# A change to a kernel

A Trainium2 kernel in raw Bass. Each change is traced through the code before it is run; then its result is given, and at the end why.

## The inputs

From the reference program:

~~~python
D_MODEL = 2048
BATCH = 1
SEQ = 256
DEPTH = 2
HEAD_DIM = 128
ATTN_WIDTH = D_MODEL // 2
N_Q_HEADS = ATTN_WIDTH // HEAD_DIM
N_KV_HEADS = max(1, N_Q_HEADS // 4)
GQA_GROUP = N_Q_HEADS // N_KV_HEADS
KV_WIDTH = N_KV_HEADS * HEAD_DIM
WINDOW = 128
BLOCK = 128
GMLP_WIDTH = D_MODEL - ATTN_WIDTH
GMLP_HEAD_DIM = 128
N_GMLP_HEADS = GMLP_WIDTH // GMLP_HEAD_DIM
CHUNK = 128
IN_WIDTH = ATTN_WIDTH + 2 * KV_WIDTH + 2 * GMLP_WIDTH
D_FF = 5632
CONV_WIDTH = 3
ROPE_THETA = 10000.0
EPS = 1e-6
MASK_VALUE = -1e30
DEPTH_2 = 1
CTX_LEN = 256
GRID_W = 64
N_MOD = 6
D_MIX = D_MODEL
HY_W = D_MIX // 2
HY_GROUPS = 8
HY_ORDER = 2
HY_PROJ = (HY_ORDER + 1) * HY_W
HY_CONV = 3
HY_POS_EMB = 33
HY_FILT_H = 64
HY_TARGET = 1e-2
HY_FAST = 0.3
HY_SLOW = 1.5
SSD_W = D_MIX - HY_W
SSD_HEADDIM = 64
SSD_HEADS = SSD_W // SSD_HEADDIM
SSD_GROUPS = 2
SSD_HPG = SSD_HEADS // SSD_GROUPS
SSD_STATE = 128
SSD_CONV = 3
SSD_CHUNK = 128
SSD_XBC = SSD_W + 2 * SSD_GROUPS * SSD_STATE
def setup_inputs(seed=0):
    out = dict(first_inputs(seed))
    for name, value in second_inputs(seed + 1).items():
        if name != "x":
            out[name + "_2"] = value
    return out
def setup_inputs(seed=0):
    import zlib
    import numpy as np
    out = dict(_drawn_inputs(seed))
    spreads = {}
    factors = {'norm1_g': 3.058,
     'q_norm_g': 8.0,
     'k_norm_g': 8.0,
     'sink': 8.0,
     'sgu_ln_g': 8.0,
     'sgu_ln_b': 8.0,
     'b_s': 7.067,
     'attn_out_g': 5.664,
     'sgu_out_g': 5.943,
     'norm2_g': 5.311,
     'conv_b': 8.0,
     'ctx_2': 6.403,
     'c_ctx_2': 8.0,
     'norm1_w_2': 11.172,
     'hy_conv_b_2': 37.171,
     'filt_freq_2': 2.672,
     'hy_norm_w_2': 56.856,
     'ssd_conv_b_2': 64.0,
     'ssd_d_2': 64.0,
     'ssd_norm_w_2': 56.0,
     'norm2_w_2': 11.215}
    for name, (base, spread) in spreads.items():
        noise = np.random.default_rng([zlib.crc32(name.encode()), seed]).standard_normal(out[name].shape)
        drawn = base * np.exp(spread * noise) if base else spread * noise
        out[name] = jnp.asarray(drawn.astype(out[name].dtype))
    for name, factor in factors.items():
        out[name] = (out[name] * factor).astype(out[name].dtype)
    return out
~~~

## The kernel

This version passes the check below. Parts that the changes do not touch are left out, as marked.

~~~python
import math
import numpy as np
D, TOK, TT, P = 2048, 256, 2, 128
KT = D // P
CH = 512
NS = 4
HD, NQ, NKV = 128, 8, 2
DFF = 5632
FT = DFF // P
NPAIR = DFF // CH
EPS = 1e-6
HYW = SSW = 1024
HY_EMB, HY_HID = 33, 64
NH, PH = 16, 64
SEG = 64
DFF2 = 8192
def shape_constants():
# ... lines 18 to 43 left out
    for name, m in (("dft", [np.cos(ang), np.sin(ang)]), ("idft", [np.cos(ang).T / TOK, np.sin(ang).T / TOK])):
        c[name] = np.stack([v.astype(f32).reshape(TT, P, TOK).transpose(1, 0, 2) for v in m], 1).copy()
    return c
def program(nc, t, out):
    import concourse.bass as bass
    from concourse import mybir
    F32, F32R = mybir.dt.float32, mybir.dt.float32r
    ALU, ACT = mybir.AluOpType, mybir.ActivationFunctionType
    X_AXIS = mybir.AxisListType.X
    ds = bass.ds
    base = [(nc.sbuf_base + 31) // 32 * 32]
    def sb(name, shape, dtype=F32, at=None):
        size = 4 * int(np.prod(shape[1:]))
        if at is None:
            at = base[0]
            base[0] = at + (size + 31) // 32 * 32
        return nc.alloc_sbuf_tensor_at(name, shape, dtype, offset=at), at
    def sbt(name, shape, dtype=F32, at=None):
        return sb(name, shape, dtype, at)[0]
    x_sb = sbt("x_sb", [P, TT, D])
    raw, lo, hi, at_raw, at_hi = [], [], [], [], []
    for s in range(NS):
        r, at = sb(f"w_raw{s}", [P, 4, CH])
        raw.append(r)
        at_raw.append(at)
        lo.append(sbt(f"w_lo{s}", [P, 4, CH], F32R, at))
        r, at = sb(f"w_hi{s}", [P, 4, CH], F32R)
        hi.append(r)
        at_hi.append(at)
    ident = sbt("ident_sb", [P, P])
    cos, at_cos = sb("cos_sb", [P, TT, 64])
    sin = sbt("sin_sb", [P, TT, 2, 64])
    band, at_band = sb("band_sb", [P, TT, TOK])
    one = sbt("one", [P, 1])
    table, at_table = sb("table", [P, 408])
    staged = sbt("staged", [P, 5, P])
    mod = sbt("mod", [P, 96, 2])
    b_ada = sbt("b_ada_sb", [P, 96])
    silu_c = sbt("silu_c", [P, 2, KT])
    st = lambda n, k: sbt(n, [P, k])
    x_parts, x_ss, x_rstd = sbt("x_parts", [P, TT, 4]), st("x_ss", TT), st("x_rstd", TT)
    nhalf = st("nhalf", 16)
    head_ss, head_rstd = st("head_ss", 20), st("head_rstd", 20)
    q_rstd = [head_rstd[:, 12 * g:12 * g + 8].rearrange("p (t h) -> p t h", t=TT) for g in range(2)]
    k_rstd = head_rstd[:, 8:12].rearrange("p (t h) -> p t h", t=TT)
    sink = st("sink_sb", NQ)
    row_max, neg_max, sink_less = (sbt(n, [P, 2, TT, 4]) for n in ("row_max", "neg_max", "sink_less"))
    sums, sink_exp, r_den = (sbt(n, [P, 2, TT, 4]) for n in ("sums", "sink_exp", "r_den"))
    ln_stats = sbt("ln_stats", [P, TT, 2, 6])
    ln_mv = sbt("ln_mv", [P, TT, 2])
    ln_var, ln_rstd = st("ln_var", TT), st("ln_rstd", TT)
    half_ss = sbt("half_ss", [P, 2, TT, 2])
    half_sum = sbt("half_sum", [P, 2, TT])
    half_rstd = sbt("half_rstd", [P, 2, TT])
    table2 = sbt("table2", [P, 192])
    scale2 = sbt("scale2", [P, 3, KT])
    c_parts, c_ss, c_rstd = sbt("c_parts", [P, TT, 4]), st("c_ss", TT), st("c_rstd", TT)
    dt_b = sbt("dt_b", [P, 32], at=at_band + 1280)
    a_log = sbt("a_log", [P, 32], at=at_band + 1408)
    d_res = sbt("d_res", [P, NH], at=at_band + 1792)
# ... lines 104 to 111 stand in the diff
        nonlocal a
        r = sbt(name, shape, dtype, a)
        a += 4 * int(np.prod(shape[1:]))
        return r
    at_qk = a
    qk = ar("qk", [P, TT, 10, HD])
    attn = sbt("attn", [P, TT, 1024], at=at_qk)
    v_sb = ar("v_sb", [P, TT, NKV * HD])
    at_gv = a
    gv = ar("gv", [P, TT, 1024])
    gu = ar("gu", [P, TT, 1024])
    at_rope = a
    rope_c = ar("rope_c", [P, 2, TT, 2, 64])
    rope_s = ar("rope_s", [P, 2, TT, 2, 64])
    at_roped = a
    roped = ar("roped", [P, TT, 10, HD])
    at_qkT = a
    qkT = ar("qkT", [P, 10, TOK])
    gated = sbt("gated", [P, TT, 1024], at=at_qkT)
    at_s0 = a
    s0 = ar("scores0", [P, TT, 4, TOK])
    scores = [s0, sbt("scores1", [P, TT, 4, TOK], at=at_roped)]
    squares = sbt("squares", [P, TT, 4, HD], at=at_s0)
    ws_raw = sbt("ws_raw", [P, 8, P], at=at_s0)
    gqk = sbt("gqk", [P, 2, 2, 64], at=at_s0 + 6144)
    at_pT = a
    pT = ar("pT", [P, TT, 4, TT, P])
    rope_t = sbt("rope_t", [P, 2, TT, 4, 64], at=at_pT)
    at_ln = a
    ln_g = ar("ln_g", [P, 1024])
    ln_b = ar("ln_b", [P, 1024])
    wsT = ar("wsT", [P, 8, P])
    assert a <= U + 88 * KB
    junk_first = sbt("junk_first", [P, CH], at=at_roped)
    junk_attn = sbt("junk_attn", [P, CH], at=at_rope)
    junk_o = sbt("junk_o", [P, CH], at=at_ln + 4096)
    junk_down = [sbt("junk_down0", [P, CH], at=U + 110 * KB), sbt("junk_down1", [P, CH], at=U + 32 * KB)]
    n1_h = [sbt("n1_h0", [P, 12, TOK], F32R, U + 88 * KB), sbt("n1_h1", [P, 4, TOK], F32R, U)]
    n1_l = [sbt("n1_l0", [P, 12, TOK], F32R, U + 100 * KB), sbt("n1_l1", [P, 4, TOK], F32R, U + 4 * KB)]
    mix_h = [sbt("mix_h0", [P, 8, TOK], F32R, at_s0), sbt("mix_h1", [P, 8, TOK], F32R, U + 88 * KB)]
    mix_l = [sbt("mix_l0", [P, 8, TOK], F32R, at_pT), sbt("mix_l1", [P, 8, TOK], F32R, U + 96 * KB)]
    def n1_high(kt):
        return n1_h[kt // 12][:, kt % 12]
    def n1_low(kt):
        return n1_l[kt // 12][:, kt % 12]
    def mix_high(kt):
        return mix_h[kt // 8][:, kt % 8]
    def mix_low_(kt):
        return mix_l[kt // 8][:, kt % 8]
    def n2_high(kt):
        return in_h[:, kt]
    def n2_low(kt):
        return in_l[:, kt]
    ah = sbt("ah", [P, FT, TOK], F32R, at=U)
    a = U + 4 * FT * TOK
    at_a = a
    act = ar("act", [P, FT, TOK])
    al = sbt("al", [P, FT, TOK], F32R, at=at_a)
    y = [ar(f"y{i}", [P, TT, CH]) for i in range(2)]
    cv = [ar(f"conv{i}", [P, 4, TOK]) for i in range(2)]
    a = U + 112 * KB
    at_sum0 = a
    at_junk2 = a + 4 * CH
# ... lines 175 to 181 stand in the diff
    diag = sbt("diag", [P, TT, P], at=at(88))
    x_n = sbt("x_n", [P, TT, D], at=at(88))
    ctx_first = sbt("ctx_first", [P, TT, D], at=at_gv)
    ada_sum = [sbt("ada_sum0", [P, CH], at=at_sum0), sbt("ada_sum1", [P, CH], at=at_junk2)]
    cond_rows = sbt("cond_rows", [P, 2, P], at=at_sum0)
    ada_last = [sbt(f"ada_last{i}", [P, CH], at=at(60 + 2 * i)) for i in range(2)]
    ctx_sb = sbt("ctx_sb", [P, TT, D], at=at(88))
    yB = [sbt(f"yB{i}", [P, TT, CH], at=at(32 + 4 * i)) for i in range(2)]
    cvB = [sbt(f"cvB{i}", [P, 4, TOK], at=at(40 + 4 * i)) for i in range(2)]
    yC = [sbt(f"yC{i}", [P, TT, CH], at=at(32 + 4 * i)) for i in range(2)]
    cvC = [sbt(f"cvC{i}", [P, 4, TOK], at=at(40 + 4 * i)) for i in range(2)]
    hy = [sbt(f"hy{i}", [P, TT, HYW], at=at(64 + 8 * i)) for i in range(3)]
    xs = [sbt(f"xs_{n}", [P, TT, SSW], at=at(88 + 8 * i)) for i, n in enumerate(("x", "ctx"))]
    zg = sbt("zg", [P, TT, SSW], at=at(96))
    states = sbt("states", [P, 2, SSW], at=at(104))
    bcT = sbt("bcT", [P, 4, TOK], at=at(48))
    b_ctx = sbt("b_ctx", [P, TT, TOK], at=at(52))
    dtn = [sbt(f"dt_{n}", [P, 4, 32], at=at(54 + i / 2)) for i, n in enumerate(
        ("raw", "abs", "exp", "w", "w2", "series", "relu", "dt", "da", "cum", "wc"))]
    dt_raw, dt_abs, dt_exp, dt_w, dt_w2, dt_q, dt_relu, dt_v, dt_da, dt_cum, dt_wc = dtn
    dt_T = sbt("dt_T", [32, 2, TOK], at=at(48))
    xw = [sbt(f"xw{i}", [P, TT, SSW], at=at(72 + 8 * i)) for i in range(2)]
    xdt = [sbt(f"xdt{i}", [P, TT, SSW], at=at(32 + 8 * i)) for i in range(2)]
    off_t = [sbt(f"off_t{i}", [P, CH], at=at(60 + 2 * i)) for i in range(2)]
    dlh = [sbt(f"dlh{i}", [P, 2, 3 * P], at=at(3 * i)) for i in range(2)]
    decays = [sbt(f"decays{i}", [P, 2, 3 * P], at=at(6 + 3 * i)) for i in range(2)]
    cbm = sbt("cbm", [P, 2, 2, 3 * P], at=at(12))
    FC = 256
    flt_h0, flt_q, flt_sum, flt_dif = (sbt(n, [P, TT, FC], at=at(80 + 2 * i)) for i, n in enumerate(("flt_h0", "flt_q", "flt_sum", "flt_dif")))
    flt_decay = sbt("flt_decay", [P, TT, FC], at=at(104))
    flt_w = sbt("flt_w", [HY_HID, 2, FC], at=at(106))
    flt_b = [sbt(f"flt_b{i}", [P, FC], at=at((108, 111)[i])) for i in range(2)]
    flt_r = sbt("flt_r", [P, FC], at=at(110))
    Yf = [[sbt(f"Yf{c}{i}", [P, TT, CH], at=at(32 + 8 * c + 4 * i)) for i in range(2)] for c in range(2)]
    Yt = [sbt(f"Yt{i}", [P, TT, CH], at=at(48 + 4 * i)) for i in range(2)]
    hy_sq = sbt("hy_sq", [P, TT, HYW], at=at(0))
    feats = sbt("feats_sb", [HY_EMB, TOK], at=at(104))
    hdn_a, hdn_n = sbt("hdn_a", [HY_HID, TOK], at=at(105)), sbt("hdn_n", [HY_HID, TOK], at=at(106))
    hdn = [sbt("hdn0", [HY_HID, TOK], at=at(107)), sbt("hdn1", [HY_HID, TOK], at=at(109))]
    g_rows = [sbt(f"g_rows{i}", [P, D], at=at(104)) for i in range(2)]
    g_diags = [sbt(f"g_diag{i}", [P, 4, P], at=(at_junk2, at_sum0)[i]) for i in range(2)]
    g_diag = g_diags[0]
    hid_h = sbt("hid_h", [P, KT, TOK], F32R, at(32))
    hid_l = sbt("hid_l", [P, KT, TOK], F32R, at(48))
    n2_f = sbt("n2_f", [P, KT, TOK], at=at(32))
    y2 = [sbt(f"y2_{i}", [P, TT, CH], at=at(88 + 4 * i)) for i in range(2)]
    res_t = [sbt(f"res_t{i}", [P, TT, CH], at=at(80 + 4 * i)) for i in range(2)]
    f_norm = sbt("f_norm", [P, D], at=at(64))
    x_g = sbt("x_g", [P, TT, 3 * CH], at=at(0))
    y_sum = [sbt(f"y_sum{i}", [P, TT, CH], at=at((96, 100, 72, 76)[i])) for i in range(4)]
    junk2 = sbt("junk2", [P, CH], at=at_junk2)
    fdft = sbt("fdft_sb", [P, 2, TT, P], at=at_junk2)
    masks = sbt("masks_sb", [P, 5, P], at=at_cos)
    fw1 = sbt("fw1", [HY_EMB, HY_HID], at=at_band + 1024)
# ... lines 236 to 266 left out
    idft_in, fnorm_in, x_up = sem("idft_in"), sem("fnorm_in"), sem("x_up")
    dft_in, flt_in, flt_taps, k_made, k_stored, k_in = (sem(n) for n in ("dft_in", "flt_in", "flt_taps", "k_made", "k_stored", "k_in0"))
    k_in = [k_in, sem("k_in1")]
    mt_used, y_done = sem("mt_used"), sem("y_done")
# ... lines 271 to 351 left out
    def product_place(l, stage, c, n):
        return place(PRODUCT_AT[l, stage, c, n])
    def later_place(l, stage, c, n, ahead):
        count, last = {"in": (4, 7), "o": (16, 1), "dn": (DN, 4)}[stage]
        c, n = c + (n + ahead) // count, (n + ahead) % count
        if c == last:
            l, stage, c = {"in": (l, "o", 0), "o": (l, "up", 0), "dn": (l + 1, "in", 0)}[stage]
        return product_place(l, stage, c, n)
    def up_place(off, rb, what):
        pos = off + (UP_ORDER.index(what) if what in UP_ORDER else UP_L + UP_ORDER.index(f"p{int(what[1:]) - 8}"))
        return pos % NS, rb + pos // NS
    def val(engine, v):
        return v if isinstance(v, int) else engine.snap(v)
    def up_iterations(engine, l, pair):
        pair(0, None, UP_AT[l] % NS, UP_AT[l] // NS + 1, l * ADA_LAYER + ADA_SINGLE // 4, 2, None)
        at0 = UP_AT[l] + UP_L
        with engine.Fori(0, (NPAIR - 1) // 2) as jj:
            j = engine.snap(jj * 2 + 1)
            rb = engine.snap(jj * (2 * UP_L // NS) + (at0 // NS + 1))
            i = engine.snap(jj + (l * ADA_LAYER + ADA_UP // 4))
            pair(j, engine.snap(jj * 2), at0 % NS, rb, i, 0, engine.snap(jj + (l * ADA_LAYER + ADA_UP // 4 - 1)))
            pair(engine.snap(jj * 2 + 2), j, at0 % NS + UP_L, rb, i, 2, None)
    def rows(w, r0, n, c0, width=CH):
        return w[ds(r0, n * P), ds(c0, width)].rearrange("(k p) n -> p k n", p=P)
    w_in2 = t["w_in"].rearrange("l r n -> (l r) n")
    w_o2 = t["w_o"].rearrange("l r n -> (l r) n")
    w_up2 = t["w_up"].rearrange("l r n -> (l r) n")
    w_dn2 = t["w_down"].rearrange("l r n -> (l r) n")
    w_ada2 = t["w_ada_2"][0]
    def layer_rows(name, l, n):
        return t[name][ds(l, 1)].rearrange("o (r p) -> (o r) p", p=P)
    W_X, W_H, W_Z = 3 * HYW, 0, 3 * HYW + SSW + 512 + 32
    CHUNKS = [(W_X, 24, CH), (W_X + CH, 28, CH), (W_X + 2 * CH, 32, 256), (W_X + 3 * CH, None, 32)]
    CHUNKS += [(W_H + c * CH, 4 * c, 0) for c in range(6)] + [(W_Z + c * CH, None, 0) for c in range(2)]
    DT = 3
    SHARED = 4
    FIRST = [0, 4, 8, 12] + [13 + 5 * c for c in range(8)]
    OUT0 = FIRST[-1] + 5
    OUT = [(0, 2), (0, 3), (1, 2), (1, 3), (0, 0), (0, 1), (1, 0), (1, 1)] + [(c, k) for c in (2, 3) for k in range(4)]
    OUT_FIRST = [min(n for n in range(16) if OUT[n][0] == c) for c in range(4)]
    OUT_LAST = [max(n for n in range(16) if OUT[n][0] == c) for c in range(4)]
    MLP0 = OUT0 + 16
    MLP_ORDER = []
    for n in range(32):
        MLP_ORDER.append(f"p{n}")
        if n % 6 == 2 and n < 24:
            MLP_ORDER.append(f"a{n // 6}")
    MLP_L = len(MLP_ORDER)
    MLP_ADA = {6 * k + 1 + h: (k, h) for k in range(4) for h in range(2)}
    MLP_TOTAL, MLP_MOD, MLP_DIAG, MLP_SPREAD, MLP_ROWS = 22, 23, 24, 25, 26
    assert MLP_L % NS == 0
    def mlp_at(what):
        return MLP0 + MLP_ORDER.index(what)
    def mlp_product(n):
# ... lines 406 to 412 stand in the diff
    def pieces_of(j):
        return [(FIRST[j] + i, q) for i, q in enumerate([0] if j == DT else range(4) if j < SHARED else (0, 1, None, 2, 3))]
    def ring(n, q=0):
        return n % NS, q * (MLP_L // NS) + (R2 + n // NS)
    def numbered(names, first):
        return {n: (i % 2, first + i // 2) for i, n in enumerate(names)}
    HY_CH = range(SHARED, SHARED + 6)
    conv_jobs = [(n, s) for n in range(3) for s in "xc"] + [(n, "x") for n in HY_CH]
    tiles_of = lambda job: 2 if job == (2, "c") else 4
    def back_units(job):
        return 0 if job == (2, "x") else 1 if job == (2, "c") else 2
    FLT_A = [-4, -1, 2, 4, 6, 8, 10, 12]
    FLT_B = [-3, 0, 3, 5, 7, 9, 11, 13]
    order = ["tab", "tab2", "f1", "f2"] + [("ctx", i) for i in range(8)]
    order += [("nm", 0)] + [("x", i) for i in range(6)] + [("nm", 1), ("x", 6), ("x", 7), ("nm", 2)]
    NM_AHEAD = {("F", 0, "c"): 3, ("B", 0, "c"): 4, ("F", 1, "c"): 5, ("B", 1, "c"): 6, ("F", 2, "x"): 7}
    for n in list(range(3)) + list(HY_CH):
        streams = "xc" if n < 3 else "x"
        for way, units in (("F", lambda s: tiles_of((n, s)) // 2), ("B", lambda s: back_units((n, s)))):
            for s in streams:
                if (way, n, s) in NM_AHEAD:
                    order.append(("nm", NM_AHEAD[way, n, s]))
                order += [(way, n, s, u) for u in range(units(s))]
    order += [("E", h, d) for h in range(NH) for d in range(2)]
    order += [("g", i) for i in range(4)]
    order += [("z", 1, i) for i in range(TT)] + [("ssd", i) for i in range(4)] + [("z", 2, i) for i in range(TT)]
    order += [("hy", i) for i in range(4)] + [("n2", i) for i in range(8)]
    UNITS = numbered(order, UL + 2)
    assert len(order) % 2 == 0
    MLP_U = UL + 2 + len(order) // 2
    uses = [[], []]
    for n in range(SHARED):
        uses[0].append(("in", n, "c"))
        uses[1].append(("in", n, "x"))
    for n in range(SHARED, 12):
        uses[n % 2].append(("in", n, "x"))
    for g in range(2):
        uses[g].append(("y", g))
    Z_PAIRS = [(0, 1), (2, 0), (1, 2), (0, 1)]
    for z, pairs in enumerate(Z_PAIRS):
        for m, p in enumerate(pairs):
            if p < 2:
                uses[p].append(("Z", z, m))
    for c in range(4):
        uses[c % 2].append(("out", c))
    USES = {u: (p, counts[p] + i) for p in range(2) for i, u in enumerate(uses[p])}
    MLP_A = [counts[p] + len(uses[p]) for p in range(2)]
    side_uses = [[], []]
    for b in range(2):
        for s in range(8):
            side_uses[b] += [("h", s), ("dft", s)]
        side_uses[b] += (["cum"], ["dt"])[b] + [("state", d) for d in range(2)] + ([("ada", ADA_BLOCK), ("ada", ADA_BLOCK + 1)], [])[b] + ["CB"] + [("off", g, i) for g in range(2) for i in range(TT)]
        side_uses[b] += [("conv", o, c) for o in range(2) for c in range(2)]
        side_uses[b] += (["root"], [])[b]
# ... lines 467 to 496 left out
    def _(sp):
# ... lines 498 to 590 left out
                        ada_load(n)
        def piece2(n, src):
            s, r = ring(n)
            piece(src, s, r)
        for k in range(2):
            piece2(k, rows(w_in_b, k * CH, 4, CHUNKS[0][0]))
        sp.dma_start(dt_b[:], t["dt_bias_2"].rearrange("o d h -> o (d h)").to_broadcast([P, 32])).then_inc(params2, 16)
        sp.dma_start(a_log[:], t["a_log_2"].rearrange("o d h -> o (d h)").to_broadcast([P, 32])).then_inc(params2, 16)
        sp.dma_start(d_res[:], t["ssd_d_2"].to_broadcast([P, NH])).then_inc(params2, 16)
        def filter_load(s):
            o, ch = s // 4, slice(s % 4 * FC, (s % 4 + 1) * FC)
            sp.wait_ge(flt_taps, s)
            w3 = t["filt_w3_2"][0].rearrange("k (o d n) -> k o d n", o=2, d=2)
            sp.dma_start(flt_w[:], w3[:, o, :, ch]).then_inc(flt_in, 16)
            sp.dma_start(flt_decay[:], t["decay"][:, :, ch]).then_inc(flt_in, 16)
            sp.dma_start(flt_b[s % 2][:], t["hy_bias_2"][:, o, ch].to_broadcast([P, FC])).then_inc(flt_in, 16)
        def filter_store(s):
            sp.wait_ge(k_made, s + 1)
            sp.dma_start(k_store[s, :, 0], flt_sum[:]).then_inc(k_stored, 16)
            sp.dma_start(k_store[s, :, 1], flt_dif[:]).then_inc(k_stored, 16)
        def filter_moves(n):
            for s in range(8):
                if n == max(3, FLT_A[s] + 5) and s < 7:
                    filter_load(s + 1)
                if n == max(3, FLT_B[s] + 5):
                    filter_store(s)
        sp.wait_ge(sin_s, 2)
        filter_load(0)
        for j, (col, _, _) in enumerate(CHUNKS):
            if j == DT:
                s, r = ring(FIRST[j])
                for h in range(2):
                    sp.wait_ge(w_free[s][h], r)
                    sp.dma_start(dt_view(raw[s], h), w_in_b[h * D // 2:(h + 1) * D // 2, col:col + 32].rearrange("(k p) n -> p k n", p=P)).then_inc(w_loaded[s][h], 16)
                filter_moves(FIRST[j])
                continue
            for n, s in pieces_of(j):
                if n < 2:
                    continue
                if s is None:
                    i, k = ADA2[n]
                    piece2(n, rows(w_ada2, k * CH, 4, i * CH))
                else:
                    piece2(n, rows(w_in_b, s * CH, 4, col))
                filter_moves(n)
        def out_piece(n):
            c, k = OUT[n]
            piece2(OUT0 + n, rows(w_out_b, k * CH, 4, c * CH))
        for n in range(2):
            out_piece(n)
        for n in (2, 3):
            for h in range(2):
                sp.wait_ge(w_free[ring(OUT0 + n)[0]][h], ring(OUT0 + n)[1])
        sp.wait_ge(k_stored, 16 * 16)
        for o in range(2):
# ... lines 646 to 653 stand in the diff
            out_piece(n)
            if n == 8:
                sp.dma_start(f_norm[:], t["final_norm_w_2"].rearrange("(o n) -> o n", o=1).to_broadcast([P, D])).then_inc(fnorm_in, 16)
        with sp.Fori(0, 4) as q:
            r = sp.snap(q * (MLP_L // NS) + R2)
            for m, what in enumerate(MLP_ORDER):
                n = int(what[1:])
                c, k = n // NS % 4, n % NS
                if what[0] == "a":
                    src = rows(w_ada2, n * CH, 4, q * CH + ADA_GATE * CH)
                elif n < 16:
                    src = rows(w1_b, k * CH, 4, q * D + c * CH)
                else:
                    src = rows(w2_b, q * D + k * CH, 4, c * CH)
                piece(src, (MLP0 + m) % NS, r + (MLP0 + m) // NS)
        for i, c in ((0, 3), (0, 0), (0, 1), (0, 2), (1, 3), (1, 2)):
            sp.wait_ge(*(((final_a, c + 1) if i == 0 and c < 3 else (final_s, (1 if i == 0 else 5 - c)))))
            src = x_sb[:, i, c * CH:(c + 1) * CH] if c == 3 else x_g[:, i, c * CH:(c + 1) * CH]
            sp.dma_start(out[0, i * P:(i + 1) * P, c * CH:(c + 1) * CH], src).then_inc(stored, 16)
        sp.wait_ge(stored, 16 * 8)
    @block.gpsimd
    def _(pool):
        def root(k, dst, src, width):
            pool.wait_ge(stat, k)
            nc.gpsimd.tensor_tensor(dst, src, nhalf[:, 0:width], ALU.pow).then_inc(rstd, 1)
        nc.gpsimd.memset(nhalf[:], -0.5)
        nc.gpsimd.memset(one[:], 1.0)
        pool.drain()
        pool.sem_inc(one_s, 1)
        for l in range(2):
            s8 = l * 8
            root(s8 + 1, x_rstd[:], x_ss[:], TT)
            root(s8 + 2, head_rstd[:, 8:12], head_ss[:, 8:12], 4)
            root(s8 + 3, head_rstd[:, 0:8], head_ss[:, 0:8], 8)
            root(s8 + 4, head_rstd[:, 12:20], head_ss[:, 12:20], 8)
            root(s8 + 5, ln_rstd[:], ln_var[:], TT)
            root(s8 + 6, half_rstd[:, 0], half_sum[:, 0], TT)
            root(s8 + 7, half_rstd[:, 1], half_sum[:, 1], TT)
            root(s8 + 8, x_rstd[:], x_ss[:], TT)
        root(17, c_rstd[:], c_ss[:], TT)
        root(18, x_rstd[:], x_ss[:], TT)
        root(19, rstd2[:, 0, 0:4], ss2[:, 0, 0:4], 4)
        root(20, rstd2[:, 1], ss2[:, 1], 16)
        root(21, x_rstd[:], x_ss[:], TT)
        for i in range(TT):
            root(22 + i, x_rstd[:, i:i + 1], x_ss[:, i:i + 1], 1)
    @block.scalar
    def _(act_):
        def split_hi(s, r, n=4):
            for h in range(2):
                ks = slice(2 * h, min(2 * h + 2, n))
                act_.wait_ge(w_loaded[s][h], r * 16)
                nc.scalar.activation(hi[s][:, ks], raw[s][:, ks], ACT.Copy).then_inc(w_hi[s][h], 1)
        def gained_hi(l, u0, n, col, dst):
            for i in range(n // 2):
# ... lines 709 to 953 left out
        def split_hi2(n, q=0):
            s, r = ring(n, q)
            for h in range(2):
                act_.wait_ge(w_loaded[s][h], r * 16)
                v = (lambda w: dt_view(w, h)) if n == FIRST[DT] else lambda w: w[:, 2 * h:2 * h + 2]
                nc.scalar.activation(v(hi[s]), v(raw[s]), ACT.Copy).then_inc(w_hi[s][h], 1)
# ... lines 960 to 985 left out
        whole_features([("x", i) for i in range(8)], in_f, in_h)
        for j in range(12):
# ... lines 988 to 1027 left out
            for st_ in ("xc" if j < SHARED else "x"):
                p, k = USES["in", j, st_]
                for i in range(TT):
# ... lines 1031 to 1033 left out
                    else:
                        cols = 256 if (j, st_) == (2, "c") else CH
                        a = nc.scalar.activation(conv_buffers(j, st_)[0][:, i, 0:cols], acc[p][i][:, 0:cols], ACT.Copy)
                a.then_inc(acc_free[p], 1)
        for g in range(2):
            with act_.Fori(0, 4) as hp:
                for m in range(2):
                    h = act_.snap(hp * 2 + (8 * g + m))
                    for d in range(2):
                        b, k = UNITS["E", 0, d]
                        if d == 0:
                            act_.wait_ge(mt_used, h + 1)
# ... lines 1046 to 1064 left out
        for name, kt0, col in (("ssd", 8, V_SSD), ("hy", 0, V_HY)):
# ... lines 1066 to 1068 left out
            for i in range(4):
                b, k = UNITS[name, i]
                act_.wait_ge(t_full[b], k)
                for f in range(2):
                    kt = 2 * i + f
                    a = nc.scalar.activation(in_h[:, kt0 + kt], tb[b][:, f * TOK:(f + 1) * TOK], ACT.Copy, scale=table2[:, col + kt:col + kt + 1])
# ... lines 1075 to 1095 left out
        for i in range(8):
            act_.wait_ge(n2_s, i + 1)
            for kt in (2 * i, 2 * i + 1):
                a = nc.scalar.activation(in_h[:, kt], n2_f[:, kt], ACT.Identity, bias=mod[:, 48 + kt, 0:1])
            a.then_inc(part2_hi, 1)
        def hidden(q, last):
            kq = q * 4 if last else act_.snap(q * 4)
            for n in range(32):
                if not (last and n >= 30):
                    s, r = ring(mlp_product(n + 2), q)
                    for h in range(2):
                        act_.wait_ge(w_loaded[s][h], r * 16)
                        nc.scalar.activation(hi[s][:, 2 * h:2 * h + 2], raw[s][:, 2 * h:2 * h + 2], ACT.Copy).then_inc(w_hi[s][h], 1)
# ... lines 1109 to 1140 left out
    def _(dve):
        def split_lo(s, r, n=4):
            for h in range(2):
                ks = slice(2 * h, min(2 * h + 2, n))
                dve.wait_ge(w_hi[s][h], r)
                nc.vector.tensor_tensor(lo[s][:, ks], raw[s][:, ks], hi[s][:, ks].bitcast(F32), ALU.subtract).then_inc(w_lo[s][h], 1)
# ... lines 1147 to 1163 left out
        def modulate(i, both):
            dve.wait_ge(ada_post, i + 1)
            if both:
# ... lines 1167 to 1203 left out
        def block_scales(which):
# ... lines 1205 to 1207 left out
            for m in which:
                kt, c, v = ((16, 0, V_N1), (16, 1, V_N1), (64, 0, V_N2))[m]
                nc.vector.scalar_tensor_tensor(scale2[:, m], mod[:, kt:kt + KT, c], 1.0, table2[:, v:v + KT], ALU.add, ALU.mult)
# ... lines 1211 to 1525 left out
        def split_lo2(n):
            s, r = ring(n)
            for h in range(2):
                dve.wait_ge(w_hi[s][h], r)
                v = (lambda w: dt_view(w, h)) if n == FIRST[DT] else lambda w: w[:, 2 * h:2 * h + 2]
                nc.vector.tensor_tensor(v(lo[s]), v(raw[s]), v(hi[s]).bitcast(F32), ALU.subtract).then_inc(w_lo[s][h], 1)
# ... lines 1532 to 1592 left out
        def per_head(x):
            return x.unsqueeze(3).to_broadcast([P, TT, NH, PH])
# ... lines 1595 to 1641 left out
        for i in range(8):
# ... lines 1643 to 1647 left out
            nc.vector.tensor_tensor(in_l[:, two], in_f[:, two], in_h[:, two].bitcast(F32), ALU.subtract).then_inc(part2_lo, 1)
        dve.sem_inc(mt_used, 2)
# ... lines 1650 to 1652 left out
        for j in range(12):
            for n, s in pieces_of(j):
# ... lines 1655 to 1685 left out
                if (j, s) == (SHARED + 1, 3):
# ... lines 1687 to 1689 left out
                    for d in range(2):
                        nc.vector.tensor_tensor(by_head(xw[d]), by_head(xs[1]), per_head(dt_wc[:, 0:2, d * NH:(d + 1) * NH]), ALU.mult).then_inc(xw_s, 1)
                if (j, s) == (11, 1):
                    b, k = UNITS["B", 9, "x", 1]
                    dve.wait_ge(t_free[b], k + 1)
                    for d in range(2):
                        nc.vector.tensor_tensor(by_head(xdt[d]), by_head(xs[0]), per_head(dt_v[:, 0:2, d * NH:(d + 1) * NH]), ALU.mult)
                    nc.vector.tensor_tensor(by_head(xs[0]), by_head(xs[0]),
                                            d_res[:].unsqueeze(1).to_broadcast([P, TT, NH]).unsqueeze(3).to_broadcast([P, TT, NH, PH]), ALU.mult)
# ... lines 1699 to 1712 left out
        def head_steps(h, m):
            step = lambda i, d: dt_da[:, i, ds(h + d * NH, 1)]
# ... lines 1715 to 1724 left out
        for g in range(2):
# ... lines 1726 to 1731 left out
            if g == 1:
                head_steps(NH - 1, 1)
                head_products(NH - 2, g, 0)
                head_products(NH - 1, g, 1)
        for g in range(2):
            for i in range(TT):
                ch = slice(g * CH, (g + 1) * CH)
                for d in range(2):
                    dve.wait_ge(side_full[d], SIDE[d]["off", g, i] + 1)
                    nc.vector.tensor_tensor(off_t[d][:].rearrange("p (h w) -> p h w", w=PH), side[d][:].rearrange("p (h w) -> p h w", w=PH),
                                            dt_cum[:, i, d * NH + 8 * g:d * NH + 8 * g + 8].unsqueeze(2).to_broadcast([P, 8, PH]), ALU.mult).then_inc(side_free[d], 1)
# ... lines 1743 to 1746 left out
                dve.wait_ge(y_done, g + 1)
# ... lines 1748 to 1779 left out
        def mix_low(m):
            name, kt0, col = (("ssd", 8, V_SSD), ("hy", 0, V_HY))[m]
            for i in range(4):
                b, _ = UNITS[name, i]
                dve.wait_ge(part2_hi, 16 + 4 * m + i + 1)
                for f in range(2):
                    kt = 2 * i + f
                    a = nc.vector.scalar_tensor_tensor(in_l[:, kt0 + kt], tb[b][:, f * TOK:(f + 1) * TOK], table2[:, col + kt:col + kt + 1],
                                                       in_h[:, kt0 + kt].bitcast(F32), ALU.mult, ALU.subtract)
# ... lines 1789 to 1816 left out
        def gated_add(g, p, c, banks, free):
            ch = slice(c * CH, (c + 1) * CH)
            for i in range(TT):
                a = nc.vector.tensor_tensor(res_t[p][:, i], banks[i][:], g_rows[g][:, ch], ALU.mult)
# ... lines 1821 to 1833 left out
        def block_n2_low(i):
            dve.wait_ge(part2_hi, 24 + i + 1)
            for kt in (2 * i, 2 * i + 1):
                a = nc.vector.scalar_tensor_tensor(in_l[:, kt], n2_f[:, kt], mod[:, 48 + kt, 0:1], in_h[:, kt].bitcast(F32), ALU.add, ALU.subtract)
# ... lines 1838 to 1848 left out
        def hidden(q, last):
            hq = 8 * q if last else dve.snap(q * 8)
            for n in range(32):
                if not (last and n >= 30):
                    s, r = ring(mlp_product(n + 2), q)
                    for h in range(2):
                        ks = slice(2 * h, 2 * h + 2)
                        dve.wait_ge(w_hi[s][h], r)
                        nc.vector.tensor_tensor(lo[s][:, ks], raw[s][:, ks], hi[s][:, ks].bitcast(F32), ALU.subtract).then_inc(w_lo[s][h], 1)
# ... lines 1858 to 1864 left out
                if n % NS == 3:
# ... lines 1866 to 1869 left out
                    if n >= 16:
                        banks, free = sum_banks[SUM_AT[c]], sum_free[SUM_AT[c]]
                        if last and c < 3:
                            gated_add(1, p, c, banks, free)
                        elif last:
                            continue
                        else:
                            for i in range(TT):
                                a = nc.vector.tensor_tensor(y_sum[c][:, i], y_sum[c][:, i], banks[i][:], ALU.add)
# ... lines 1879 to 1930 left out
    def _(pe):
        def product(p, s, r, high, low, k0, first, final):
            for k in range(4):
# ... lines 1934 to 1936 left out
                for i in range(TT):
                    tok = slice(i * P, (i + 1) * P)
                    nc.tensor.matmul(acc[p][i][:], high(kt)[:, tok], hi[s][:, k], start=(kt == first), stop=False)
                    nc.tensor.matmul(acc[p][i][:], high(kt)[:, tok], lo[s][:, k], start=False, stop=False)
                    last = nc.tensor.matmul(acc[p][i][:], low(kt)[:, tok], hi[s][:, k], start=False, stop=(kt == final))
                if k % 2 == 1:
                    last.then_inc(w_free[s][k // 2], 1)
        def ada_total(i, both):
            pe.wait_ge(ada_mod, i + 1)
            pe.wait_ge(ada_sums, i + 1)
            n = 2 if both else 1
# ... lines 1948 to 1992 left out
        for l in range(2):
# ... lines 1994 to 2041 left out
            for c in range(7):
                p = take_acc("in", c)
                for s in range(NS):
                    if c == 0:
                        chunk_ready(l, U_N1, s)
                    product(p, *product_place(l, "in", c, s), n1_high, n1_low, 4 * s, 0, KT - 1)
# ... lines 2048 to 2093 left out
            for n, (c, k) in enumerate(O_SEQ):
# ... lines 2095 to 2100 left out
                product(ACC[l, "o", c][0], *product_place(l, "o", 0, n), mix_high, mix_low_, 4 * k, 0, KT - 1)
# ... lines 2102 to 2120 left out
            def up_pair(j, before, off, rb, i, q0, total):
                def up_product(n):
                    product((vp, gp)[n // 4], *up_place(off, rb, f"p{n}"), n2_high, n2_low, 4 * (n % 4), 0, KT - 1)
# ... lines 2124 to 2145 left out
                    if c == 0:
                        pe.wait_ge(al_s, l * DN + i + 1)
                    k = DN_KT[i] if c == 0 else i
                    first, final = (4 * DN_KT[0], 4 * DN_KT[-1] + 3) if c == 0 else (0, FT - 1)
                    product(p, *product_place(l, "dn", c, i), lambda kt: ah[:, kt], lambda kt: al[:, kt], 4 * k, first, final)
                    if (c, i) == (0, 0):
                        turn_chunk(NPAIR - 1, 1)
                    if (c, i) == (1, 1):
                        if l == 0:
                            turn_tables(1)
                        else:
                            pe.wait_ge(staged2, 16 * 12)
                            turn2("tab", [staged[:, 0]])
                            turn2("tab2", [staged[:, 1]])
                    if l == 0 and c > 0 and i == 2:
                        added("dn", c - 1)
                        turn_x(1, U_N1, c - 1)
                    if (l, c) == (1, 2) and i in (3, 6):
                        b = fill(f"f{i // 3}")
                        if i == 3:
                            pe.wait_ge(filt_in, 16 * 7)
                            last = nc.tensor.matmul(tb[b][0:HY_HID, 0:TOK], fw1[:], feats[:], start=True, stop=True)
                        else:
                            pe.wait_ge(sin_s, 1)
                            last = nc.tensor.matmul(tb[b][0:HY_HID, 0:TOK], fw2[:], hdn[0][:], start=True, stop=True)
                        last.then_inc(t_full[b], 1)
                    if (c, i) in DN_TOTAL:
                        total = l * ADA_LAYER + DN_TOTAL[c, i]
                        ada_total(total, total < ADA_BOTH)
                    if l == 1 and c == 3 and 6 <= i <= 9:
                        pe.wait_ge(ctx_n, 2)
                        for u in (2 * (i - 6), 2 * (i - 6) + 1):
                            turn2(("ctx", u), [ctx_sb[:, j, kt * P:(kt + 1) * P] for kt in (2 * u, 2 * u + 1) for j in range(TT)])
        def product2(n, k0, streams, q=0, first=0, final=KT - 1, frees=True):
            s, r = ring(n, q)
            for h in range(2):
                pe.wait_ge(w_lo[s][h], r)
                wh, wl = hi[s][:, 2 * h:2 * h + 2], lo[s][:, 2 * h:2 * h + 2]
                for banks, h_, l_, cols in streams:
                    for k in range(2):
                        kt = k0 + 2 * h + k
                        for i in range(TT):
                            tok = slice(i * P, (i + 1) * P)
                            o = banks[i][:, 0:cols]
                            nc.tensor.matmul(o, h_[:, kt, tok], wh[:, k, 0:cols], start=(kt == first), stop=False)
                            nc.tensor.matmul(o, h_[:, kt, tok], wl[:, k, 0:cols], start=False, stop=False)
                            last = nc.tensor.matmul(o, l_[:, kt, tok], wh[:, k, 0:cols], start=False, stop=(kt == final))
                if frees:
                    last.then_inc(w_free[s][h], 1)
        def product_features(n, k0, banks, q):
            s, r = ring(n, q)
            for k in range(4):
                kt, h = k0 + k, k // 2
                if k % 2 == 0:
# ... lines 2200 to 2213 stand in the diff
            s, r = ring(n)
            for h in range(2):
                pe.wait_ge(w_lo[s][h], r)
                wh, wl = dt_view(hi[s], h), dt_view(lo[s], h)
                for banks, h_, l_, done in streams:
                    o = banks[0][0:32, 0:TOK]
                    for k in range(KT // 2):
                        kt = KT // 2 * h + k
                        nc.tensor.matmul(o, wh[:, k], h_[:, kt], start=(kt == 0), stop=False)
                        nc.tensor.matmul(o, wl[:, k], h_[:, kt], start=False, stop=False)
                        last = nc.tensor.matmul(o, wh[:, k], l_[:, kt], start=False, stop=(kt == KT - 1))
                    if done is not None and h == 1:
                        last.then_inc(done, 1)
                last.then_inc(w_free[s][h], 1)
        def turn_dt():
            for s in "xc":
                read(("in", DT, s))
            o = fill_side(1, "dt")
            for m in range(2):
                for i in range(TT):
                    at_ = 32 * (2 * m + i)
                    last = nc.tensor.transpose(o[:, at_:at_ + 32], dt_T[:, m, i * P:(i + 1) * P], ident[0:32, 0:32])
            last.then_inc(side_full[1], 1)
        def take(use):
            p, k = USES[use]
            pe.wait_ge(acc_free[p], k)
            return p
        def read(use):
            p, k = USES[use]
            pe.wait_ge(acc_free[p], k + 1)
        def emptied(u):
            b, k = UNITS[u]
            pe.wait_ge(t_free[b], k + 1)
        def fill_side(b, use):
            k = SIDE[b][use]
            if k > 0:
                pe.wait_ge(side_free[b], k)
            return side[b]
        def turn_x2(u):
            pe.wait_ge(xn_ready, 2)
            turn2(("x", u), [x_n[:, j, kt * P:(kt + 1) * P] for kt in (2 * u, 2 * u + 1) for j in range(TT)])
        def forward(n, s):
            read(("in", n, s))
            y_ = conv_buffers(n, s)[0]
            for u in range(tiles_of((n, s)) // 2):
                turn2(("F", n, s, u), [y_[:, i, f * P:(f + 1) * P] for f in (2 * u, 2 * u + 1) for i in range(TT)])
        def backward(n, s):
            cv_ = conv_buffers(n, s)[1]
            for u in range(tiles_of((n, s)) // 2):
                emptied(("F", n, s, u))
            if (n, s) == (2, "c"):
                turn2(("B", n, s, 0), [cv_[:, f, i * P:(i + 1) * P] for i in range(TT) for f in range(2)])
            else:
                for i in range(TT):
                    turn2(("B", n, s, i), [cv_[:, f, i * P:(i + 1) * P] for f in range(4)])
        LE, GT, ONES, LT, GE = range(5)
        def running_sums():
            o = fill_side(0, "cum")
            pe.wait_ge(da_s, 1)
            for m in range(2):
                near = ((LE, GE), (GT, LT))[m]
                for i in range(TT):
                    for d in range(2):
                        at_ = 64 * m + 32 * i + NH * d
                        other = (i == 1) == ((m == 0) == (d == 0))
                        col = lambda k: dt_da[:, 2 * m + k, d * NH:(d + 1) * NH]
                        last = nc.tensor.matmul(o[:, at_:at_ + NH], masks[:, near[d]], col(i), start=True, stop=not other)
                        if other:
                            last = nc.tensor.matmul(o[:, at_:at_ + NH], masks[:, ONES], col(1 - i), start=False, stop=True)
# ... lines 2283 to 2321 left out
        for j in range(12):
            cols = CHUNKS[j][2]
            streams = [(acc[take(("in", j, "x"))], in_h, in_l, 32 if j == DT else CH)]
            if j < SHARED:
                streams.append((acc[take(("in", j, "c"))], hc_h, hc_l, cols))
# ... lines 2327 to 2371 left out
        def head_sums(h, m):
            pe.wait_ge(dlh_s, h + 1)
            for d in range(2):
# ... lines 2375 to 2377 left out
                own = ((0, 0), (2 * P, P)) if d == 0 else ((P, 0), (2 * P, 2 * P))
                across = P if d == 0 else 0
                for at_, l0 in own:
# ... lines 2381 to 2385 left out
        def head_outputs(h, g, m, at_):
# ... lines 2387 to 2392 left out
            last.then_inc(mt_used, 1)
        head_sums(0, 0)
        for g in range(2):
# ... lines 2396 to 2401 left out
            if g == 1:
                head_sums(NH - 1, 1)
                head_outputs(NH - 2, g, 0, 6 * PH)
                head_outputs(NH - 1, g, 1, 7 * PH)
            nc.tensor.sem_inc(y_done, 1)
# ... lines 2407 to 2433 left out
        def inverse(z):
            o, c = z // 2, z % 2
            pe.wait_ge(yf_s, z + 1)
            for i in range(TT):
                o_ = fill_side(i, ("conv", o, c))
                for m in range(2):
                    for ft in range(TT):
                        last = nc.tensor.matmul(o_[:], idft[:, m, ft, i * P:(i + 1) * P], Yf[c][m][:, ft], start=(m + ft == 0), stop=(m + ft == 2))
# ... lines 2442 to 2454 left out
        pe.wait_ge(idft_in, 16)
# ... lines 2456 to 2467 left out
        for n, (c, k) in enumerate(OUT):
# ... lines 2469 to 2476 left out
            product2(OUT0 + n, 4 * k, [(acc[c % 2], in_h, in_l, CH)], 0, 4 * OUT[OUT_FIRST[c]][1], 4 * OUT[OUT_LAST[c]][1] + 3)
# ... lines 2478 to 2487 left out
        def last_rows(banks):
            for i in range(TT):
                tok = slice(i * P, (i + 1) * P)
                for n in (30, 31):
                    s, r = ring(mlp_product(n), 3)
                    for k in range(4):
# ... lines 2494 to 2496 left out
                        nc.tensor.matmul(banks[i][:], hid_h[:, kt, tok], hi[s][:, k], start=False, stop=False)
                        nc.tensor.matmul(banks[i][:], hid_h[:, kt, tok], lo[s][:, k], start=False, stop=False)
                        last = nc.tensor.matmul(banks[i][:], hid_l[:, kt, tok], hi[s][:, k], start=False, stop=(kt == KT - 1))
# ... lines 2500 to 2564 left out
~~~

## The check

Each version is built for the chip and then run in the instruction-level simulator with its race detector on. The run must end, and the outputs must be finite and agree with the reference within bounds. A version can fail by a data race, a semaphore race, a deadlock, NaN or inf, wrong values, a read of memory that it has not written, or a refusal by the build. The simulator fills memory that was never written with NaN and refuses most reads of bytes that still belong to an earlier tile.

## Change 1, to the kernel above

~~~diff
--- before.py
+++ after.py
@@ -104,8 +104,8 @@
     filt = sbt("filt", [HY_HID, 3])
     not_first = st("not_first_sb", 1)
     ss2, rstd2 = sbt("ss2", [P, 2, 16]), sbt("rstd2", [P, 2, 16])
-    in_hl, U = sb("in_hl", [P, 2, KT, TOK], F32R)
-    in_h, in_l = in_hl[:, 0], in_hl[:, 1]
+    in_hl, U = sb("in_hl", [P, KT, 2, TOK], F32R)
+    in_h, in_l = in_hl[:, :, 0], in_hl[:, :, 1]
     KB = 1024
     a = U + 8 * KB
     def ar(name, shape, dtype=F32):
@@ -175,7 +175,7 @@
     a += 8 * CH
     assert a <= nc.sbuf_usable_end, (a, nc.sbuf_usable_end)
     at = lambda kb: U + int(kb * 1024)
-    in_f = sbt("in_f", [P, KT, TOK], at=at(16))
+    in_f = sbt("in_f", [P, KT, TOK], at=at(32))
     hc_h = sbt("hc_h", [P, KT, TOK], F32R, at(64))
     hc_f = sbt("hc_f", [P, KT, TOK], at=at(48))
     hc_l = sbt("hc_l", [P, KT, TOK], F32R, at(48))
@@ -406,7 +406,7 @@
         return mlp_at(f"p{n}") if n < 32 else MLP_L + mlp_at(f"p{n - 32}")
     s_hyb, s_fw = (OUT0 + 2) % NS, (OUT0 + 3) % NS
     K = [[sbt(f"K{o}{i}", [P, TT, HYW], at=(at_raw, at_hi)[i][(s_hyb, s_fw)[o]]) for i in range(2)] for o in range(2)]
-    idft = sbt("idft_sb", [P, 2, TT, TOK], at=at(18))
+    idft = sbt("idft_sb", [P, 2, TT, TOK], at=at(8))
     k_store = nc.dram_tensor("k_store", (8, P, 2, TT, FC), F32, kind="Internal").ap()
     R2 = RING1 // NS + 1
     ADA2 = {FIRST[j] + 2: (ADA_BLOCK + (j - SHARED) // 4, (j - SHARED) % 4) for j in range(SHARED, 12)}
@@ -646,8 +646,8 @@
             for m in range(2):
                 for q in range(4):
                     sp.dma_start(K[o][m][:, :, q * FC:(q + 1) * FC], k_store[4 * o + q, :, m]).then_inc(k_in[o], 16)
-            if o == 0:
-                sp.dma_start(idft[:], t["idft"]).then_inc(idft_in, 16)
+        sp.wait_ge(mt_used, NH + 2)
+        sp.dma_start(idft[:], t["idft"]).then_inc(idft_in, 16)
         for n in range(2, 16):
             if n < 4:
                 sp.wait_ge(yf_s, 2 * n - 2)
@@ -2200,14 +2200,13 @@
                     pe.wait_ge(w_lo[s][h], r)
                 for f in range(4):
                     cols = slice(f * P, (f + 1) * P)
-                    both = banks[f][:].rearrange("p (a n) -> p a n", a=2)
-                    own = banks[f][:, 0:TOK]
+                    pair, own = in_hl[:, kt].rearrange("p a n -> p (a n)"), banks[f][:, 0:TOK]
                     if kt < KT - 1:
-                        nc.tensor.matmul(both, hi[s][:, k, cols], in_hl[:, :, kt], start=(kt == 0), stop=False)
-                        last = nc.tensor.matmul(own, lo[s][:, k, cols], in_hl[:, 0, kt], start=False, stop=False)
+                        nc.tensor.matmul(banks[f][:], hi[s][:, k, cols], pair, start=(kt == 0), stop=False)
+                        last = nc.tensor.matmul(own, lo[s][:, k, cols], in_h[:, kt], start=False, stop=False)
                     else:
-                        nc.tensor.matmul(own, lo[s][:, k, cols], in_hl[:, 0, kt], start=False, stop=False)
-                        last = nc.tensor.matmul(both, hi[s][:, k, cols], in_hl[:, :, kt], start=False, stop=True)
+                        nc.tensor.matmul(own, lo[s][:, k, cols], in_h[:, kt], start=False, stop=False)
+                        last = nc.tensor.matmul(banks[f][:], hi[s][:, k, cols], pair, start=False, stop=True)
                 if k % 2 == 1:
                     last.then_inc(w_free[s][h], 1)
         def product_dt(n, streams):
~~~

### Trace

1. The diff, hunk by hunk.
- Hunk 1: `in_hl` goes from [P, 2, KT, TOK] to [P, KT, 2, TOK]; `in_h`, `in_l` become interleaved views; same 32 KiB at U.
- Hunk 2: `in_f` moves from `at(16)` to `at(32)`, 16 KiB.
- Hunk 3: `idft` moves from `at(18)` to `at(8)`, 4 KiB.
- Hunk 4: the `idft` load on SP moves behind both `K` loads and behind a new `sp.wait_ge(mt_used, NH + 2)`.
- Hunk 5: `product_features` takes `in_hl[:, kt]` flattened as moving operand into `banks[f][:]`.

2. Byte map. One tile of TOK fp32 is 1 KiB. Before: `in_h[:, kt]` at U + kt KiB, `in_l[:, kt]` at U + 16 + kt. After: `in_h[:, kt]` at U + 2kt, `in_l[:, kt]` at U + 2kt + 1. So kt 0 is 0..2 KiB, kt 4 is 8..10, kt 8 is 16..18, kt 15 is 30..32. Tiles 0..7 now fill 0..16 KiB and tiles 8..15 fill 16..32 KiB. Before, tiles 8..15 sat at 8..16 (high) and 24..32 (low), tiles 0..7 at 0..8 and 16..24. The size is unchanged, so the allocation cannot fail on space.

3. Hunk 5. `in_hl[:, kt]` is [P, 2, 256], contiguous, so "p (a n)" gives 512 columns: high in 0..255, low in 256..511. `banks[f][:]` was 512 wide already (it was rearranged with a=2), one bank by the Trainium skill page "PSUM — Partial Sum Buffer". At kt 0 the first matmul has `start=True` over all 512 columns, then `own` adds the `lo` term on 0..255. At kt 15 `own` goes first and the full matmul carries `stop=True`. Column meaning equals the old `both` view. Operands are F32R in SBUF, output in PSUM; the increments of `w_free` are untouched. This hunk computes the same sums.

4. Other users of the views. `in_h[:, kt]`, `h_[:, kt, tok]`, `in_h[:, two]` are now strided by 512 elements over kt, each dim inside the partition row. `.bitcast(F32)` keeps the element size. These stay legal.

5. Hunk 2, why and against what. The old `in_f` shared the bytes of `in_l` and was subtracted in place: `tensor_tensor(in_l[:, two], in_f[:, two], in_h[:, two].bitcast(F32), ALU.subtract)`. Interleaving forces it out, to 32..48 KiB. Those bytes also carry `yB` (32..40) and `cvB` (40..48), `yC`, `cvC`, later `xdt`, `Yf`, `hid_h`, `n2_f`. `in_f` is written by `whole_features([("x", i) for i in range(8)], in_f, in_h)` on ScalarE and read by VectorE in eight trips, each incrementing `part2_lo`. Is a conv buffer written before the last read? ScalarE writes `conv_buffers(j, st_)[0]` from `acc[p]` after the j = 0 product, which consumes all 16 tiles of `in_l`, each produced by the very instruction that reads `in_f`. The waits on `part2_lo` and on the accumulator are left out; the data chain itself puts the conv write after the last `in_f` read. Before `in_f`, 32..48 belongs to layer-1 tensors: `ah` (0..44), `act`/`al` from 44, `junk_down1` at 32. `ah` also covered the old place 16..32, but `al` at 44..48 and `junk_down1` are new neighbours. `x_n` is turned only after `xn_ready`, which follows the final `x_sb` and therefore the last down product that reads `ah` and `al`. The `junk_down` writes feed statistics of that same `x`; their lines are left out. No fault shows here.

6. Hunk 3, the lifetime of `idft`. It now occupies 8..12 KiB. Tenants of these bytes: `decays[0]` at 6..9, `decays[1]` at 9..12, `hy_sq` at 0..8 (adjacent, no overlap), `cbm` from 12 (adjacent), and `in_hl` tiles 4 and 5. The old place 18..22 overlapped `cbm`? `cbm` is [P, 2, 2, 384], 6 KiB, 12..18, so no; the old place was `in_l` tiles 2..5, which belong to the "hy" half, written only after the inverse transforms. The new place is again tiles 4, 5 of the "hy" half (`("hy", 0, V_HY)`, kt0 = 0), whose values come from the convolution that reads `idft`. The "ssd" half (`kt0 = 8`) now writes 16..32 KiB, which would have hit 18..22; hence the move.

7. The "ssd" half at 16..32 against `cbm` at 12..18. Tile 8 covers 16..18, overlapping `cbm`. Before, high tiles 8..15 at 8..16 overlapped `decays` and `cbm` as well. The "ssd" units transpose the normalised SSD output, which depends on all heads, and these are the readers of `cbm` in `head_products`; VectorE passes `dve.wait_ge(y_done, g + 1)` after its head loop. The dependence through the data orders the write after the last `cbm` read. `fdft` sits at `at_junk2`, outside this range.

8. Hunk 4, counting `mt_used`. Increments: `dve.sem_inc(mt_used, 2)` once, then `last.then_inc(mt_used, 1)` in each `head_outputs`, 16 heads. Values: 2 after the seed, 3 after head 0, 10 after head 7, 18 after head 15. `NH + 2` = 18 is the final value, met only by all increments, so no choice of increments exists. ScalarE's `act_.wait_ge(mt_used, h + 1)` shows the meaning: head h may refill a two-deep buffer once head h − 2 is used. That reads 1 at h = 0, 16 at h = 15, consistent up to one slot, and unchanged.

9. Does 18 free 8..12 KiB? The last increment rides on the last matmul of head 15. The Trainium skill page "TensorE: Matmul & The Clock Gate" states that matmuls start and end in program order, so all earlier matmul reads of `decays` and of `in_hl` tiles 4, 5 (the twelve input chunks) are complete. ScalarE writes and VectorE accesses of `decays` for heads 14 and 15 are producers of those matmuls through `head_products`; that body is left out. VectorE's own `in_l` writes precede the input products. On the printed lines the load lands after every earlier tenant.

10. Can the new wait hang? SP blocks after `out_piece(0)`, `out_piece(1)` and the `K` loads. Reaching 18 needs the head loop, which needs the input chunks, the ADA pieces and the filter moves, all issued earlier in SP's program. What SP issues later is the `idft` load, `out_piece(2..15)`, already behind `yf_s`, the `f_norm` load, the MLP pieces and the output stores, all needed only after the head loop on TensorE. `pe.wait_ge(idft_in, 16)` stands after the head loop in TensorE's program. No cycle forms. `idft_in` still receives one DMA, 16 in all; by the skill page "DMA: Bandwidth & Descriptors" the full 16 means the data has landed.

11. Remaining overlays of 0..32 KiB. `dlh` (0..6), `hy_sq` (0..8), `x_g` (0..12): `hy_sq` now overlaps high and low tiles 0..3 instead of high tiles 0..7, all "hy" half, written after the norm that `hy_sq` feeds; and the "ssd" half no longer touches 8..16. `x_g` is used in the last MLP round, after matmuls that read `in_hl` for n < 16; its guard is left out, and the range it overlaps was `in_h` before and is read by the same matmuls now. In layers 0 and 1, `n2_high`/`n2_low` write 0..32 in a new order over `qk`/`attn` (8..18), `v_sb`, `gv` (20..28), `gu` (28..36); these writes follow the last reads of those tensors, so the order inside the range does not matter.

12. Weighing. No hunk yields a certain fault. The possible ones are a race of the `idft` DMA with `decays` accesses in omitted lines, and a race of `in_f` at 32..48 with `junk_down1` or the conv buffers. The riskiest new access is the `idft` load onto 8..12 KiB, closed by `sp.wait_ge(mt_used, NH + 2)`. The version is expected to pass.

Verdict before the run: it passes the check (chance of passing: 80 in 100).

### Result

The version passed the check. It also gave the right result on a Trainium2 chip.

## Why change 1 passed

A near version failed with a data race:

~~~text
RaceCondition: Single-core race (core 0)
WRITE(idft_sb_246) without proper synchronization with prior op READ(decays0_195) which is PE instruction #11374, but this WRITE is only synchronized with PE instructions through #11368. The current op is SDMA packets on HWDGE queue of SP (qSPDynamicHW) engines 0,1,2,3,4,5,6,7,8,9,10,11,12,13,14,15 (#1074 on engine 0).
Prior Instruction I-19891 :  PE Matmult out=[dt.float32@acc11_set+384:[[512, 128], [1, 64]]] in=[dt.float32@xdt1_190_set+1920:[[2048, 128], [1, 64]], dt.float32@decays0_195_set+512:[[768, 128], [1, 128]]] start_tensor_calc=False stop_tensor_calc=True tile_size=(128, 128) tile_position=(0, 0)  update:S[mt_used]++1
[cut]
~~~

From that version to this one:

~~~diff
--- before.py
+++ after.py
@@ -647,5 +647,5 @@
                 for q in range(4):
                     sp.dma_start(K[o][m][:, :, q * FC:(q + 1) * FC], k_store[4 * o + q, :, m]).then_inc(k_in[o], 16)
-        sp.wait_ge(y_done, 2)
+        sp.wait_ge(mt_used, NH + 2)
         sp.dma_start(idft[:], t["idft"]).then_inc(idft_in, 16)
         for n in range(2, 16):
~~~

The change interleaves `in_h` and `in_l`, which pushes `idft` to `at(8)`, 8..12 KiB. That range holds the last 1 KiB of `decays[0]` (6..9) and all of `decays[1]` (9..12), which TensorE reads in `head_outputs`. This load was the easiest place to break. `sp.wait_ge(mt_used, NH + 2)` keeps it right: the seed `dve.sem_inc(mt_used, 2)` plus 16 increments from `last.then_inc(mt_used, 1)` give 18, and the last one rides on the final matmul of head 15.

The near version waited on `y_done` instead. That semaphore is raised by `nc.tensor.sem_inc(y_done, 1)`, a standalone instruction behind the matmuls. The rule comes from the Trainium skill page "PSUM — Partial Sum Buffer": an increment attached to the producing matmul fires on completion, while a sequencer instruction waits only for earlier dispatch. The page shows this with a `nop` and counts semaphore operations among the same sequencer-only instructions. The message agrees: the write to `idft_sb_246` was synchronized with PE only through #11368, while the read of `decays0_195` was #11374, the matmul carrying `update:S[mt_used]++1`.

`y_done` remains in the passing kernel, waited on by VectorE (`dve.wait_ge(y_done, g + 1)`); what VectorE reads after that wait, and what else guards it, is left out. Before the change, `idft` at 18..22 KiB did not overlap `decays`. The near version on the chip: not run.

The trace in hindsight. The forecast was right. Steps 8 and 9 decided it: 18 is the final count of `mt_used`, and the last increment sits on a matmul. Step 7 leaned on `dve.wait_ge(y_done, g + 1)` without noting that `y_done` is a standalone increment, the signal that proved too weak for `idft`; its data-chain argument carried the step. Step 8 left "consistent up to one slot" unresolved; the count is exact, since with the seed of 2 the wait for `h + 1` is met when head h − 2 is done (3 at h = 2, 16 at h = 15). Steps 5, 9 and 11 rested on left-out lines (`part2_lo` waits, `head_products`, the `x_g` guard). In this version the detector reported neither race that step 12 kept open, `idft` against `decays` or `in_f` at 32..48 KiB; the near version failed by a race of `idft` against `decays`.

To carry over. When a DMA destination moves onto bytes that matmuls read, check that the DMA's wait covers the last reading matmul, for example through an increment attached to it or to a later matmul, and that the count includes that increment. A standalone `sem_inc` issued after the matmuls, with no drain and no wait that covers them in between, does not show that they have completed.
